# A change to a kernel

A Trainium2 kernel in Tile. Each change is traced through the code before it is run; then its result is given, and at the end why.

## The inputs

From the reference program:

~~~python
D_MODEL = 1024
BATCH = 1
SEQ = 512
DEPTH = 2
GRID_W = 64
CTX_LEN = 256
HEAD_DIM = 128
N_Q_HEADS = 8
N_KV_HEADS = 2
Q_PER_KV = N_Q_HEADS // N_KV_HEADS
ATTN_WIDTH = N_Q_HEADS * HEAD_DIM
KV_WIDTH = N_KV_HEADS * HEAD_DIM
ROPE_THETA = 10000.0
ROPE_AXIS_DIM = HEAD_DIM // 2
ROPE_FREQS = ROPE_AXIS_DIM // 2
Q_BLOCK = 128
SC_WIDTH = D_MODEL
SC_KERNEL = 3
CF_WIDTH = D_MODEL
CF_KERNEL = 31
N_BRANCHES = 3
D_FF = 4 * D_MODEL
NORM_EPS = 1e-6
LN_EPS = 1e-5
OFF_Q = 0
OFF_K = OFF_Q + ATTN_WIDTH
OFF_V = OFF_K + KV_WIDTH
OFF_SC = OFF_V + KV_WIDTH
OFF_CF = OFF_SC + 3 * SC_WIDTH
OFF_GATE = OFF_CF + 2 * CF_WIDTH
D_IN = OFF_GATE + N_BRANCHES * D_MODEL
kernel_name = "hybrid_gated_attn_shortconv_conformer_dit"
_first_inputs = setup_inputs
~~~

The reference program's inputs, by name, type and shape:

~~~text
x: float32 [1, 512, 1024]
c: float32 [1, 1024]
ctx: float32 [1, 256, 1024]
c_ctx: float32 [1024]
w_mod: float32 [2, 1024, 6144]
b_mod: float32 [2, 6144]
g_norm1: float32 [2, 1024]
g_norm2: float32 [2, 1024]
w_in: float32 [2, 1024, 9728]
q_gain: float32 [2, 128]
k_gain: float32 [2, 128]
w_attn_out: float32 [2, 1024, 1024]
w_sc_conv: float32 [2, 3, 1024]
w_sc_out: float32 [2, 1024, 1024]
w_cf_conv: float32 [2, 31, 1024]
b_cf_conv: float32 [2, 1024]
g_cf_ln: float32 [2, 1024]
b_cf_ln: float32 [2, 1024]
w_cf_out: float32 [2, 1024, 1024]
b_cf_out: float32 [2, 1024]
w_o: float32 [2, 1024, 1024]
w_mlp_in: float32 [2, 1024, 4096]
w_mlp_out: float32 [2, 4096, 1024]
g_final: float32 [1024]
~~~

## The kernel

This version passes the check below. Parts that the changes do not touch are left out, as marked.

~~~python
from contextlib import ExitStack
import concourse.bass as bass
import concourse.tile as tile
from concourse import mybir
F32 = mybir.dt.float32
F32R = mybir.dt.float32r
AF = mybir.ActivationFunctionType
ALU = mybir.AluOpType
AX = mybir.AxisListType
PSUM = bass.MemoryType.PSUM
DRAM = bass.MemoryType.DRAM
P = 128
D = 1024
KT = D // P
TL = 512
TC = 256
T = TL + TC
NB_L = TL // P
NB_C = TC // P
NB = NB_L + NB_C
DEPTH = 2
N_FF = 32
FF_CHUNK = 8
K_CF = 31
PAD = K_CF // 2
OFF_K, OFF_V, OFF_SC = 1024, 1280, 1536
OFF_CF, OFF_GATE = 4608, 6656
EPS = 1e-6
LN_EPS = 1e-5
N_A, N_X = 36, 12
N_RAW, N_SPLIT = 4, 4
LEAD = 6
TAPS = 4
Q_GAP = 2
MOD_LATE = 3
P_DVE = ()
CTX_FROM = 4
CTX_STEP = 2
V_LATE = 2
W_O_STEP = 5
N_IN_STEP = 2
def run_all(*gs):
    for g in gs:
        for _ in g:
            pass
class Backbone:
    def __init__(self, ctx, tc, ins, out):
        self.tc, self.nc, self.i, self.out = tc, tc.nc, ins, out
        self.const = ctx.enter_context(tc.tile_pool(name="const", bufs=1))
        self.act = ctx.enter_context(tc.tile_pool(name="act", bufs=1))
        self.small = ctx.enter_context(tc.tile_pool(name="small", bufs=1))
        self.psa = ctx.enter_context(tc.tile_pool(name="psa", bufs=2, space=PSUM))
        self.phase = None
        self.psum_phase(4, 0)
        self.dram = ctx.enter_context(tc.tile_pool(name="dram", bufs=1, space=DRAM))
        self.bg = []
        self.lo_engine = tc.nc.vector
        self.n = 0
    def A(self, cols=T, dt=F32):
        return self.act.tile([P, cols], dt, name="ta", tag="A", bufs=N_A)
    def W(self, tag, bufs, shape, dt=F32):
        return self.act.tile([P] + shape, dt, name=tag, tag=tag, bufs=bufs)
    def X(self, cols=D, dt=F32):
        return self.act.tile([P] + (cols if isinstance(cols, list) else [cols]), dt, name="tx", tag="X", bufs=N_X)
    def st(self, cols=8):
        return self.small.tile([P, cols], F32, name="st", tag="st", bufs=24)
    def PA(self):
        return self.psa.tile([P, 1024], F32, name="pa", tag="pa")
    def PB(self):
        return self.psb.tile([P, 512], F32, name="pb", tag="pb")
    def PV(self):
        return self.psv.tile([P, 1024], F32, name="pv", tag="pv")
    def psum_phase(self, n_b, n_v):
        if self.phase is not None:
            self.phase.close()
        self.phase = ExitStack()
        self.psb = self.phase.enter_context(self.tc.tile_pool(name="psb", bufs=n_b, space=PSUM))
        if n_v:
            self.psv = self.phase.enter_context(self.tc.tile_pool(name="psv", bufs=n_v, space=PSUM))
    def spill(self, shape):
        self.n += 1
        return self.dram.tile(shape, F32, name=f"spill{self.n}")
    def step(self, n=1):
        for _ in range(n):
            for g in list(self.bg):
                if next(g, None) is None:
                    self.bg.remove(g)
    def drain(self, g):
        while g in self.bg:
            if next(g, None) is None:
                self.bg.remove(g)
    def unit(self, src, shape):
        return self.halves(self.load(src, shape), shape)
    def load(self, src, shape):
        nc = self.nc
        raw = self.W("wraw", N_RAW, shape)
        if isinstance(src, list):
            for k, part in enumerate(src):
                nc.sync.dma_start(out=raw[:, k].rearrange("p (s c) -> p s c", s=2), in_=part)
        else:
            nc.sync.dma_start(out=raw, in_=src)
        return raw
    def halves(self, raw, shape):
        nc = self.nc
        hi = self.W("whi", N_SPLIT, shape, F32R)
        nc.scalar.copy(hi, raw)
        lo = self.W("wlo", N_SPLIT, shape, F32R)
        self.lo_engine.tensor_tensor(lo, raw, hi.bitcast(F32), op=ALU.subtract)
        return hi, lo
    def w_cols(self, w, c0):
        return self.unit(w[:, c0:c0 + P].rearrange("(k p) c -> p k c", p=P), [KT, P])
    def w_rows(self, w, r0, c0, cols):
        per = 1024 // cols
        got = []
        for u in range(KT // per):
            r = r0 + u * per * P
            hi, lo = self.unit(w[r:r + per * P, c0:c0 + cols].rearrange("(k p) c -> p k c", p=P), [per, cols])
            got += [(hi[:, k], lo[:, k]) for k in range(per)]
        return got
    def split(self, src, hi, lo, eng=None, act=True):
        nc = self.nc
        if act:
            nc.scalar.copy(hi, src)
        else:
            nc.vector.tensor_copy(hi, src)
        (eng or nc.gpsimd).tensor_tensor(lo, src, hi.bitcast(F32), op=ALU.subtract)
    def mm3(self, ps, ah, al, bh, bl, start, stop):
        nc = self.nc
        nc.tensor.matmul(ps, ah, bh, start=start, stop=False)
        nc.tensor.matmul(ps, al, bh, start=False, stop=False)
        nc.tensor.matmul(ps, ah, bl, start=False, stop=stop)
    def gemm_fm(self, w, c0, act, segs):
        ws = self.w_cols(w, c0)
        ps = self.PA()
        self.fm(ps, ws, act, segs)
        self.step()
        return ps
    def fm(self, ps, ws, act, segs):
        for s, e in segs:
            for k in range(KT):
                self.mm3(ps[:, s:e], ws[0][:, k], ws[1][:, k], act[k][0][:, s:e], act[k][1][:, s:e],
                         k == 0, k == KT - 1)
    def gemm_tm(self, ps, ws, act, b):
        c = slice(b * P, (b + 1) * P)
        for k in range(KT):
            self.mm3(ps, act[k][0][:, c], act[k][1][:, c], ws[k][0], ws[k][1], k == 0, k == KT - 1)
    def setup(self):
        nc, i, c = self.nc, self.i, self.const
        self.ident = c.tile([P, P], F32, name="ident")
        nc.sync.dma_start(out=self.ident, in_=i["ident"])
        self.nhalf = c.tile([P, 8], F32, name="nhalf")
        nc.gpsimd.memset(self.nhalf, -0.5)
        rows = self.X(P)
        nc.sync.dma_start(out=rows[0:KT], in_=i["c"][0].rearrange("(k p) -> k p", p=P))
        nc.sync.dma_start(out=rows[KT:2 * KT], in_=i["c_ctx"].rearrange("(k p) -> k p", p=P))
        ps = self.PB()
        nc.tensor.transpose(ps[:, 0:2 * KT], rows[0:2 * KT], self.ident[0:2 * KT, 0:2 * KT])
        sg = self.st(2 * KT)
        nc.scalar.activation(sg, ps[:, 0:2 * KT], AF.Sigmoid)
        self.cs = c.tile([P, KT, 32], F32, name="cs")
        nc.vector.memset(self.cs, 0.0)
        for r in range(2):
            nc.vector.tensor_tensor(self.cs[:, :, r:r + 1], ps[:, r * KT:(r + 1) * KT][:, :, None],
                                    sg[:, r * KT:(r + 1) * KT][:, :, None], op=ALU.mult)
        self.ones = c.tile([P, 2, 32], F32, name="ones")
        nc.gpsimd.memset(self.ones, 0.0)
        for b in range(2):
            nc.gpsimd.memset(self.ones[:, b, b:b + 1], 1.0)
        self.mc = [c.tile([P, 2, 48], F32, name=f"mc{l}") for l in range(DEPTH)]
        self.cols = {}
        self.scale = [c.tile([P, 2, 2, KT], F32, name=f"scale{l}") for l in range(DEPTH)]
        self.gates = {}
        self.sums = {}
    def setup_cols(self, l):
        nc, i = self.nc, self.i
        names = ["g_norm1", "g_norm2", "b_cf_conv", "g_cf_ln", "b_cf_ln", "b_cf_out"]
        self.cols[l] = self.small.tile([P, 336], F32, name="cols", tag="cols", bufs=1)
        rows = self.X(P)
        nc.scalar.dma_start(out=rows[72:88], in_=i["b_mod"][l, 0:2 * D].rearrange("(k p) -> k p", p=P))
        for n, name in enumerate(names):
            nc.scalar.dma_start(out=rows[n * KT:(n + 1) * KT], in_=i[name][l].rearrange("(k p) -> k p", p=P))
        nc.scalar.dma_start(out=rows[48:72], in_=i["w_sc_conv"][l].rearrange("t (k p) -> (t k) p", p=P))
        yield True
        wc = i["w_cf_conv"][l].rearrange("t (k p) -> (t k) p", p=P)
# ... lines 185 to 188 left out
        for parts in (((rows, 88, 0),), ((ra, 124, 88), (rb, 124, 212))):
            ps = self.PA() if l == 0 else self.PB()
            for r, n, o in parts:
                nc.tensor.transpose(ps[:, o:o + n], r[0:n], self.ident[0:n, 0:n])
            c0, c1 = parts[0][2], o + n
            nc.vector.tensor_copy(self.cols[l][:, c0:c1], ps[:, c0:c1])
            yield True
        self.col = {name: (lambda k, n=n, l=l: self.cols[l][:, n * KT + k:n * KT + k + 1])
                    for n, name in enumerate(names)}
        self.col["sc"] = lambda t, k, l=l: self.cols[l][:, 48 + t * KT + k:49 + t * KT + k]
        self.col["cf"] = lambda t, k, l=l: self.cols[l][:, 88 + t * KT + k:89 + t * KT + k]
    def first_modulation(self, q):
        nc, i = self.nc, self.i
        raws = []
        for k in range(KT):
            raw = self.A(512)
            src = i["w_mod"][0, k * P:(k + 1) * P, 0:2 * D].rearrange("p (s c) -> p s c", s=2)
            nc.sync.dma_start(out=raw.rearrange("p (s c) -> p s c", s=2), in_=src[:, :, q * 256:(q + 1) * 256])
            raws.append(raw)
        yield True
        pa = self.PA()
        for k in range(KT):
            g = k % 4
            nc.tensor.matmul(pa[32 * g:32 * g + 32, 0:512], self.cs[:, k], raws[k], start=k < 4, stop=k >= KT - 4)
        del raws, raw
        rows = self.A(512)
        nc.vector.tensor_copy(rows, pa[:, 0:512])
        yield True
        for j in range(4):
            nc.tensor.transpose(pa[:, 512 + j * P:512 + (j + 1) * P], rows[:, j * P:(j + 1) * P], self.ident)
        parts = pa[:, 512:1024].rearrange("p (s k g c) -> p s k c g", s=2, k=2, g=4)
        o = slice(2 * q, 2 * q + 2)
        for s in range(2):
            to = self.mc[0][:, :, s * KT:(s + 1) * KT][:, :, o].rearrange("p b k -> p k b")
            nc.vector.tensor_reduce(out=to, in_=parts[:, s, :, 0:2], axis=AX.X, op=ALU.add)
            bias = self.cols[0][:, 72 + s * KT:72 + (s + 1) * KT][:, o]
            nc.vector.tensor_tensor(to, to, bias[:, :, None].broadcast_to([P, 2, 2]), op=ALU.add)
        nc.vector.scalar_tensor_tensor(self.scale[0][:, 0, :, o].rearrange("p b k -> p k b"), to, 1.0,
                                       self.cols[0][:, o][:, :, None].broadcast_to([P, 2, 2]),
                                       op0=ALU.add, op1=ALU.mult)
        yield True
    def bias_rows(self, l, r):
        nc = self.nc
        mrow = self.small.tile([P, 512], F32, name="mrow", tag="mrow", bufs=1)
        nc.gpsimd.memset(mrow, 0.0)
        for g in range(4):
            c0 = r * 2048 + g * 512
            nc.sync.dma_start(out=mrow[32 * g:32 * g + 2],
                              in_=self.i["b_mod"][l:l + 1, c0:c0 + 512].broadcast_to([2, 512]))
        return mrow
    def modulation_apart(self, l, r, nb):
        nc, i = self.nc, self.i
        mrow = self.bias_rows(l, r)
        for h in range(2):
            c0 = r * 2048 + h * 1024
            acc = [self.X() for _ in range(nb)]
            for k in range(KT):
                raw = self.W("wraw", N_RAW, [1024])
                nc.sync.dma_start(out=raw, in_=i["w_mod"][l, k * P:(k + 1) * P, c0:c0 + 1024])
                for b in range(nb):
                    c = self.cs[:, k, b:b + 1]
                    if k == 0:
                        nc.scalar.activation(acc[b], raw, AF.Copy, scale=c)
                    else:
                        nc.vector.scalar_tensor_tensor(acc[b], raw, c, acc[b], op0=ALU.mult, op1=ALU.add)
                yield True
            yield True
            yield True
            ps = self.PB()
            for b in range(nb):
                for g in range(2):
                    at = 32 * (2 * h + g)
                    nc.tensor.matmul(ps[at:at + 32], self.ones[:, b], acc[b][:, g * 512:(g + 1) * 512],
                                     start=b == 0, stop=b == nb - 1)
            o = slice(64 * h, 64 * h + 64)
            nc.vector.tensor_tensor(mrow[o], ps[o], mrow[o], op=ALU.add)
            del acc
        yield from self.modulation_out(l, r, mrow)
    def modulation_out(self, l, r, mrow):
        nc = self.nc
        if r > 0:
            self.gates[l, r] = self.spill([2, D])
            for h in range(2):
                row = 32 * (h if r == 1 else 2 + h)
                nc.sync.dma_start(out=self.gates[l, r][:, h * 512:(h + 1) * 512], in_=mrow[row:row + 2])
        for _ in range(MOD_LATE):
            yield True
        pt = self.PB()
        for j in range(4):
            nc.tensor.transpose(pt[:, j * P:(j + 1) * P], mrow[:, j * P:(j + 1) * P], self.ident)
        for b in range(2):
            nc.vector.tensor_copy(
                self.mc[l][:, b, r * 16:(r + 1) * 16].rearrange("p (g j) -> p j g", j=4),
                pt.rearrange("p (j g c) -> p j g c", j=4, c=32)[:, :, :, b])
        yield True
    def norm_scale(self, l, which):
        nc = self.nc
        for b in range(2):
            c0 = 8 if which == 0 else 32
            nc.vector.scalar_tensor_tensor(self.scale[l][:, which, b], self.mc[l][:, b, c0:c0 + 8], 1.0,
                                           self.cols[l][:, which * KT:(which + 1) * KT], op0=ALU.add, op1=ALU.mult)
    def gate_rows(self, l, r, nb):
        got = []
        for b in range(nb):
            t = self.small.tile([P, D], F32, name="gt", tag="gt", bufs=2)
            self.nc.sync.dma_start(out=t, in_=self.gates[l, r][b:b + 1, :].broadcast_to([P, D]))
            got.append(t)
        return got
    def rstd(self, ss, n, mul, add):
        nc = self.nc
        m, r = self.st(), self.st()
        nc.gpsimd.tensor_scalar(out=m[:, 0:n], in0=ss, scalar1=mul, scalar2=add, op0=ALU.mult, op1=ALU.add)
        nc.gpsimd.tensor_tensor(r[:, 0:n], m[:, 0:n], self.nhalf[:, 0:n], op=ALU.pow)
        return r[:, 0:n]
    def half_square(self, b, x, h):
        nc = self.nc
        o = slice(h * 512, (h + 1) * 512)
        ss = self.sums.pop(b, None)
        at = 0 if ss is None else 2
        if at == 0:
            ss = self.sums[b] = self.st()
        nc.scalar.activation(self.A(512), x[:, o], AF.Square, accum_out=ss[:, at:at + 1])
        if at == 0:
            nc.gpsimd.tensor_scalar(out=ss[:, 1:2], in0=ss[:, 0:1], scalar1=1.0, scalar2=D * EPS,
                                    op0=ALU.mult, op1=ALU.add)
            return None
        nc.gpsimd.tensor_scalar(out=ss[:, 3:4], in0=ss[:, 2:3], scalar1=ss[:, 1:2], scalar2=1.0 / D,
                                op0=ALU.add, op1=ALU.mult)
        nc.gpsimd.tensor_tensor(ss[:, 4:5], ss[:, 3:4], self.nhalf[:, 0:1], op=ALU.pow)
        return ss[:, 4:5]
    def modulate(self, l, which, b, xns, c0, hs, wide=False):
        nc = self.nc
        n = len(xns) * P
        for j in range(KT):
            if wide and j % (1024 // n) == 0:
                pa = self.PA()
            at = j % (1024 // n) * n
            ps = pa[:, at:at + n] if wide else self.PB()
            for q, xn in enumerate(xns):
                nc.tensor.transpose(ps[:, q * P:(q + 1) * P], xn[:, j * P:(j + 1) * P], self.ident)
            a = self.scale[l][:, which, b, j:j + 1]
            s0 = 0 if which == 0 else 24
            sh = self.mc[l][:, b, s0 + j:s0 + j + 1]
            hi, lo = hs[j]
            nc.scalar.activation(hi[:, c0:c0 + n], ps[:, 0:n], AF.Identity, bias=sh, scale=a)
            h = self.A(512)
            if j % 2:
                nc.scalar.activation(h[:, 0:n], ps[:, 0:n], AF.Identity, bias=sh, scale=a)
            else:
                nc.vector.tensor_scalar(out=h[:, 0:n], in0=ps[:, 0:n], scalar1=a, scalar2=sh, op0=ALU.mult, op1=ALU.add)
            nc.vector.tensor_tensor(lo[:, c0:c0 + n], h[:, 0:n], hi[:, c0:c0 + n].bitcast(F32), op=ALU.subtract)
            yield True
    def new_pairs(self, n=KT, cols=T):
        return [(self.A(cols, F32R), self.A(cols, F32R)) for _ in range(n)]
    def qk_gemm(self, ws, hs, p):
        nc = self.nc
        ps = self.PB()
        for b in range(2):
            self.gemm_tm(ps[:, b * 256:(b + 1) * 256], ws, hs, 2 * p + b)
        return ps
    def rotary_in(self, l):
        nc, i = self.nc, self.i
        gains, ropes = [], []
        for name in ("k_gain", "q_gain"):
            g = self.small.tile([P, P], F32, name="gain", tag="gain", bufs=2)
            nc.sync.dma_start(out=g, in_=i[name][l:l + 1, :].broadcast_to([P, P]))
            gains.append(g)
        for g in gains:
            rope = self.X(D)
            nc.sync.dma_start(out=rope, in_=i["rope"])
            ropes.append(rope)
        self.tables = gains, ropes
    def rotary(self):
        nc = self.nc
        for g, rope in zip(*self.tables):
            nc.vector.tensor_tensor(rope.rearrange("p (q d) -> p q d", d=P), rope.rearrange("p (q d) -> p q d", d=P),
                                    g[:, None, :].broadcast_to([P, 8, P]), op=ALU.mult)
    def w_qk(self, w, u):
        src = w[u * 256:(u + 1) * 256, 0:2 * D].rearrange("(k p) (s c) -> p k s c", p=P, s=2)
        return self.load([src[:, k, :, 0:256] for k in range(2)], [2, 512])
    def qk_halves(self, raw):
        hi, lo = self.halves(raw, [2, 512])
        return [(hi[:, k], lo[:, k]) for k in range(2)]
    def qk_gemm_all(self, ws, hs, coming):
        nc = self.nc
        ps = [self.PB() for _ in range(NB_L)]
        for k in range(KT):
            next(coming, None)
            for b in range(NB_L):
                c = slice(b * P, (b + 1) * P)
                self.mm3(ps[b], hs[k][0][:, c], hs[k][1][:, c], ws[k][0], ws[k][1], k == 0, k == KT - 1)
        return self.qk_out(ps[0:2]), self.qk_out(ps[2:4])
    def qk_out(self, ps, both=True):
        nc = self.nc
        tk, tq = self.X(512), self.X(512) if both else None
        for b in range(2):
            nc.scalar.copy(tk[:, b * 256:(b + 1) * 256], ps[b][:, 256:512])
            if both:
                nc.vector.tensor_copy(tq[:, b * 256:(b + 1) * 256], ps[b][:, 0:256])
        return tk, tq
    def qk_pair(self, ps, p, gain, rope, apart=False):
        nc = self.nc
        t, t2 = self.X(512) if apart else ps, self.X(512)
# ... lines 392 to 409 left out
    def to_heads(self, t, p, dst):
        nc = self.nc
        ps = self.PB()
        for h in range(2):
            for b in range(2):
                nc.tensor.transpose(ps[:, (2 * h + b) * P:(2 * h + b + 1) * P],
                                    t[:, (2 * b + h) * P:(2 * b + h + 1) * P], self.ident)
        for h in range(2):
            hi, lo = dst[h]
            o = slice(2 * p * P, (2 * p + 2) * P)
            self.split(ps[:, h * 256:(h + 1) * 256], hi[:, o], lo[:, o], eng=nc.vector)
    def attention(self, l, hs, full, coming):
        nc, i = self.nc, self.i
        w = i["w_in"][l]
        heads = []
        def later(keep):
            while len(heads) > keep:
                self.to_heads(*heads.pop(0))
        def key(t, p):
            t, ss = self.qk_pair(t, p, gains[0], ropes[0])
            r = self.rstd(ss[:, 0:4], 4, 1.0 / P, EPS)
            for q in range(4):
                nc.gpsimd.tensor_scalar(out=t[:, q * P:(q + 1) * P], in0=t[:, q * P:(q + 1) * P],
                                        scalar1=r[:, q:q + 1], scalar2=1.0, op0=ALU.mult, op1=ALU.mult)
            heads.append((t, p, kt))
        def query(g, t, p, apart=False):
            qt, qr = qs[g]
            t, ss = self.qk_pair(t, p, gains[1], ropes[1], apart)
            m = self.st()
            nc.gpsimd.tensor_scalar(out=m[:, 0:4], in0=ss[:, 0:4], scalar1=1.0, scalar2=P * EPS,
                                    op0=ALU.mult, op1=ALU.add)
            nc.gpsimd.tensor_tensor(qr[:, 2 * p:2 * p + 2].rearrange("p b h -> p (b h)"), m[:, 0:4],
                                    self.nhalf[:, 0:4], op=ALU.pow)
            heads.append((t, p, qt))
        def new_queries(g):
            qs[g] = self.new_pairs(2), self.small.tile([P, NB, 2], F32, name="qr", tag="qr", bufs=3)
        qs, probs = {}, {}
        ws = []
        coming = coming(ws)
# ... lines 449 to 451 left out
        gains, ropes = self.tables
        for p, (tk, tq) in enumerate(pairs):
            key(tk, p)
            query(0, tq, p)
        pa = self.PA()
        ps = [pa[:, 0:512], pa[:, 512:1024]]
        o = slice(0 if full else 256, 512)
        for k in range(KT):
            next(coming, None)
            for b in range(2):
                c = slice((NB_L + b) * P, (NB_L + b + 1) * P)
                self.mm3(ps[b][:, o], hs[k][0][:, c], hs[k][1][:, c], ws[k][0][:, o], ws[k][1][:, o],
                         k == 0, k == KT - 1)
        tk, tq = self.qk_out(ps, full)
        key(tk, 2)
        if full:
            query(0, tq, 2)
        vt = self.new_pairs(2)
        def v_heads():
            ws = self.w_rows(w, 0, OFF_V, 256)
            for p in range(3):
                ps = self.PB()
                for b in range(2):
                    blk = 2 * p + b
                    self.gemm_tm(ps[:, b * 256:(b + 1) * 256], ws, hs, blk)
                    hi, lo = vt[blk // 3]
                    o = slice((blk % 3) * 256, (blk % 3 + 1) * 256)
                    self.split(ps[:, b * 256:(b + 1) * 256], hi[:, o], lo[:, o], eng=nc.vector)
                later(len(heads) - 2 if p == 0 else 0)
                yield True
        spill = [self.spill([P, T]) for _ in range(8)]
        def queries(g):
            ws = self.w_rows(w, 0, g * 256, 256)
            new_queries(g)
            for p in range(3 if full else 2):
                query(g, self.qk_gemm(ws, hs, p), p, True)
                yield True
                for at in range(1, 4):
                    if at == Q_GAP:
                        later(0)
                    yield True
        def vslice(kb, kv):
            hi, lo = vt[kb // 3]
            o = slice((kb % 3) * 256 + kv * P, (kb % 3) * 256 + (kv + 1) * P)
            return hi[:, o], lo[:, o]
        def scores(n, part):
            h = n % 2
# ... lines 499 to 503 left out
            if part == 2:
                s = self.PB()
                w_ = TC
            for q in range(2):
# ... lines 508 to 534 left out
        def transposed(n, part, kb):
            first = 0 if part < 2 else NB_L
            pt = self.PB()
            for b in range(2):
                for q in range(2):
                    o = slice((kb + b - first) * P, (kb + b - first + 1) * P)
                    nc.tensor.transpose(pt[:, b * 256 + q * P:b * 256 + (q + 1) * P], probs[n, part][q][:, o], self.ident)
            pp = self.X(1024, F32R)
            self.split(pt, pp[:, 0:512], pp[:, 512:1024], eng=nc.vector)
            return pp
# ... lines 545 to 594 left out
        for _ in range(LEAD):
            score_item()
            next(vg, None)
        before = []
        for k, step in enumerate(steps):
# ... lines 600 to 605 left out
        for at in before:
            values(*at)
        return spill
    def cf_conv(self, l, k, u, n, dst, full):
        nc = self.nc
        v = self.X()
        c = self.col
        nc.scalar.activation(v[:, 0:n], u[:, 0:n], AF.Identity, bias=c["b_cf_conv"](k), scale=c["cf"](0, k))
        pv = self.PV()
        for t in range(1, K_CF):
            nc.vector.scalar_tensor_tensor((v if t == K_CF - 1 else pv)[:, 0:n], u[:, t:t + n], c["cf"](t, k),
                                           (v if t == 1 else pv)[:, 0:n], op0=ALU.mult, op1=ALU.add)
            if t % TAPS == 0:
                yield True
        self.bg.append(self.conv_out(k, v, dst, full))
    def conv_out(self, k, v, dst, full):
        nc = self.nc
        yield True
        yield True
        yield True
        nb = NB if full else NB_L
# ... lines 627 to 635 left out
        yield True
    def padded(self, ps, other, pad, full):
        nc = self.nc
        u = self.X()
        nc.gpsimd.memset(u[:, 0:pad], 0.0)
        nc.gpsimd.memset(u[:, pad + TL:2 * pad + TL], 0.0)
        nc.vector.tensor_tensor(u[:, pad:pad + TL], ps[:, 0:TL], other[:, 0:TL], op=ALU.mult)
        if full:
            nc.gpsimd.memset(u[:, 2 * pad + T:3 * pad + T], 0.0)
            nc.vector.tensor_tensor(u[:, 2 * pad + TL:2 * pad + T], ps[:, TL:T], other[:, TL:T], op=ALU.mult)
        return u
    def sigmoid(self, ps, n, dst=None):
        g = self.A() if dst is None else dst
        self.nc.scalar.activation(g[:, 0:n], ps[:, 0:n], AF.Sigmoid)
        return g
    def layer(self, l, hs, x_src, full, last, coming):
# ... lines 652 to 654 left out
        segs = ((0, TL), (TL, T)) if full else ((0, TL),)
        nb = NB if full else NB_L
        o_dram = self.attention(l, hs, full, coming)
        self.lo_engine = nc.gpsimd
# ... lines 659 to 673 left out
                def convs():
                    for kk in range(KT):
                        while len(conv) <= kk:
                            yield True
                        yield from self.cf_conv(l, kk, conv[kk][1], T + PAD if full else TL, v_dram, full)
# ... lines 679 to 710 left out
        self.lo_engine = nc.vector
        self.psum_phase(4, 0)
        zs = []
        def norm_conv():
            for b in range(nb):
                z = self.X()
                nc.sync.dma_start(out=z, in_=v_dram[:, b])
                bs = self.small.tile([P, 2, 6], F32, name="bs", tag="bs", bufs=4)
# ... lines 719 to 731 left out
        for k in range(KT):
# ... lines 733 to 736 left out
            nc.vector.tensor_tensor(g[:, 0:n], ps[:, 0:n], g[:, 0:n], op=ALU.mult)
            nc.gpsimd.tensor_tensor(t[:, 0:n], t[:, 0:n], g[:, 0:n], op=ALU.add)
            nc.sync.dma_start(out=mb[k][:, 0:n], in_=t[:, 0:n])
        self.drain(ln)
        ts = self.new_pairs()
        gs = []
        for k in range(KT):
            g, b_ = self.col["g_cf_ln"](k), self.col["b_cf_ln"](k)
            sg, t = self.A(), self.X(T)
            for s, e in segs:
                pt = self.PB()
                for b in range(s // P, e // P):
                    nc.tensor.transpose(pt[:, b * P - s:(b + 1) * P - s], zs[b][:, k * P:(k + 1) * P], self.ident)
                nc.scalar.activation(sg[:, s:e], pt[:, 0:e - s], AF.Sigmoid, bias=b_, scale=g)
                nc.vector.tensor_scalar(out=t[:, s:e], in0=pt[:, 0:e - s], scalar1=g, scalar2=b_,
                                        op0=ALU.mult, op1=ALU.add)
            nc.vector.tensor_tensor(t[:, 0:n], t[:, 0:n], sg[:, 0:n], op=ALU.mult)
            self.split(t[:, 0:n], ts[k][0][:, 0:n], ts[k][1][:, 0:n])
            gs.append(self.sigmoid(self.gemm_fm(w, OFF_GATE + 2 * D + k * P, hs, segs), n,
                                   self.A() if k < 2 else self.X(T)))
        ms = self.new_pairs()
        for k in range(KT):
            t = self.X(T)
            nc.sync.dma_start(out=t[:, 0:n], in_=mb[k][:, 0:n])
            ps = self.gemm_fm(i["w_cf_out"][l], k * P, ts, segs)
            nc.vector.scalar_tensor_tensor(gs[k][:, 0:n], ps[:, 0:n], self.col["b_cf_out"](k), gs[k][:, 0:n],
                                           op0=ALU.add, op1=ALU.mult)
            nc.gpsimd.tensor_tensor(t[:, 0:n], t[:, 0:n], gs[k][:, 0:n], op=ALU.add)
            self.split(t[:, 0:n], ms[k][0][:, 0:n], ms[k][1][:, 0:n], eng=nc.vector)
        self.drain(mods[1])
        gt = self.gate_rows(l, 1, 2 if full else 1)
        self.norm_scale(l, 1)
        xs = [None] * nb
        h2 = self.new_pairs()
        group = NB_L if full else 2
        xns = []
        part = iter(())
        orders = ((0, range(group)), (1, range(group)), (1, range(group, nb)), (0, range(group, nb)))
        for q, (h, blocks) in enumerate(orders):
            if q != 2:
                ws = self.w_rows(i["w_o"][l], 0, h * 512, 512)
            if q == 3:
                self.lo_engine = nc.gpsimd
            for b in blocks:
                if xs[b] is None:
                    xs[b] = self.X()
                    nc.sync.dma_start(out=xs[b], in_=x_src(b))
                ps = self.PB()
                self.gemm_tm(ps, ws, ms, b)
                for _ in range(W_O_STEP):
# ... lines 787 to 789 left out
                if r is not None:
                    xns.append(self.X())
                    nc.vector.tensor_scalar(out=xns[b], in0=xs[b], scalar1=r, scalar2=None, op0=ALU.mult)
                    if b == group - 1:
                        part = self.modulate(l, 1, 0, xns[:group], 0, h2, wide=True)
        run_all(part)
        part = self.modulate(l, 1, int(full), xns[group:], group * P, h2)
        gt = None
        hid = [None] * N_FF
        nxt = None
        def relu2(f, ps):
            hi, lo = self.new_pairs(1)[0]
            v = self.A()
            nc.vector.tensor_scalar(out=v[:, 0:n], in0=ps[:, 0:n], scalar1=0.0, scalar2=None, op0=ALU.max)
            nc.scalar.activation(hi[:, 0:n], v[:, 0:n], AF.Square)
            nc.vector.tensor_tensor(v[:, 0:n], v[:, 0:n], v[:, 0:n], op=ALU.mult)
            nc.gpsimd.tensor_tensor(lo[:, 0:n], v[:, 0:n], hi[:, 0:n].bitcast(F32), op=ALU.subtract)
            hid[f] = (hi, lo)
        def up(f):
            relu2(f, self.gemm_fm(i["w_mlp_in"][l], f * P, h2, segs))
        n_early = 2 if full else 4
        early = []
        for f in range(n_early):
            if full:
                ps = self.PA()
            else:
                if f % 2 == 0:
                    pa = self.PA()
                ps = pa[:, (f % 2) * 512:(f % 2 + 1) * 512]
            ws = self.w_cols(i["w_mlp_in"][l], f * P)
            self.fm(ps, ws, h2, ((0, group * P),))
            early.append((ps, ws))
            if full or f >= 2:
                for _ in range(KT // 2):
                    next(part, None)
        for f, (ps, ws) in enumerate(early):
            self.fm(ps, ws, h2, ((group * P, n),))
            relu2(f, ps)
        gt = self.gate_rows(l, 2, 2 if full else 1)
        if not last:
            nxt = self.ahead(l + 1)
            self.bg.append(nxt)
        else:
            gf = self.small.tile([P, D], F32, name="gt", tag="gt", bufs=2)
            nc.sync.dma_start(out=gf, in_=i["g_final"][None, :].broadcast_to([P, D]))
            self.g_final = gf
            self.ys = {}
        self.lo_engine = nc.vector
        for f in range(n_early, FF_CHUNK):
            up(f)
        for c in range(N_FF // FF_CHUNK):
# ... lines 841 to 843 left out
            else:
                self.drain(nxt)
            orders = ((0, range(nb)), (1, range(nb)))
            if end == N_FF:
                orders = ((0, range(group)), (1, range(group)), (1, range(group, nb)), (0, range(group, nb)))
            at = None
            for q, (h, blocks) in enumerate(orders):
                if h != at:
                    ws = self.w_rows(i["w_mlp_out"][l], c * FF_CHUNK * P, h * 512, 512)
                    at = h
                for b in blocks:
                    ps = self.PB()
                    self.gemm_tm(ps, ws, hid[c * FF_CHUNK:end], b)
                    self.step()
                    self.residual(xs[b], ps, gt[b >= NB_L], h)
                    for _ in range(N_IN_STEP):
                        next(part, None)
                    if end == N_FF:
                        self.finish(l, b, xs[b], h)
                        if not last and (b, h) == (group - 1, 1):
                            part = self.modulated_in(l + 1)
            for f in range(end + 1, min(end + FF_CHUNK, N_FF)):
                up(f)
    def finish(self, l, b, x, h):
        nc = self.nc
        o = slice(h * 512, (h + 1) * 512)
        if l == DEPTH - 1:
            first = b not in self.sums
# ... lines 872 to 874 left out
            r = self.half_square(b, x, h)
            (nc.gpsimd if first else nc.vector).tensor_tensor(y[:, o], x[:, o], self.g_final[:, o], op=ALU.mult)
            if first:
                return
            u = slice(512 - h * 512, 1024 - h * 512)
            nc.vector.tensor_scalar(out=y[:, o], in0=y[:, o], scalar1=r, scalar2=None, op0=ALU.mult)
            nc.scalar.activation(y[:, u], y[:, u], AF.Copy, scale=r)
            nc.sync.dma_start(out=self.out[0, b * P:(b + 1) * P, u], in_=y[:, u])
            nc.scalar.dma_start(out=self.out[0, b * P:(b + 1) * P, o], in_=y[:, o])
# ... lines 884 to 888 left out
    def modulated_in(self, l):
        if l > 0:
            self.norm_scale(l, 0)
        self.hs = self.new_pairs() if l > 0 else []
        self.lat = self.modulate(l, 0, 0, self.xns[:NB_L], 0, self.hs, wide=True)
        return self.lat
    def norm_in(self, b, x, xn, ps):
        nc = self.nc
        ss = self.st()
        nc.scalar.activation(ps, x, AF.Square, accum_out=ss[:, 0:1])
        r = self.rstd(ss[:, 0:1], 1, 1.0 / D, EPS)
        nc.vector.tensor_scalar(out=xn, in0=x, scalar1=r, scalar2=None, op0=ALU.mult)
        self.xns.append(xn)
    def ahead(self, l):
        cols = self.setup_cols(l)
        next(cols)
        next(cols)
        for _ in range(4):
            yield True
        yield from cols
        yield from self.mods_apart(l, range(3))
    def mods_apart(self, l, rounds):
        for r in rounds:
            yield from self.modulation_apart(l, r, 2 if r == 0 or l < DEPTH - 1 else 1)
    def residual(self, x, ps, gt, h):
        nc = self.nc
        t = self.A(512)
        o = slice(h * 512, (h + 1) * 512)
        nc.vector.tensor_tensor(t, ps, gt[:, o], op=ALU.mult)
        nc.vector.tensor_tensor(x[:, o], x[:, o], t, op=ALU.add)
    def run(self):
# ... lines 920 to 923 left out
        def read(blocks):
            xs = [self.X() for _ in blocks]
            for b, x in zip(blocks, xs):
                nc.sync.dma_start(out=x, in_=x_in(b))
            yield True
            for b, x in zip(blocks, xs):
                self.norm_in(b, x, x, self.X())
            yield True
        lat, self.read_ctx = read(range(NB_L)), read(range(NB_L, NB))
        self.first_cols = self.setup_cols(0)
        next(self.first_cols)
        next(lat)
        self.quarters = [self.first_modulation(q) for q in range(4)]
        self.qk_raws = []
        for q in range(2):
            self.qk_raws.append(self.w_qk(i["w_in"][0], q))
            next(self.quarters[q])
        next(lat)
        next(self.first_cols)
        self.keep = self.spill([TL, D])
        for l in range(DEPTH):
            last = l == DEPTH - 1
            x_src = x_in if l == 0 else (lambda b: self.keep[b * P:(b + 1) * P])
            if l == 0:
                self.modulated_in(l)
            self.layer(l, self.hs, x_src, not last, last, self.first_in if l == 0 else self.next_in)
    def ctx_in(self, l):
        part = self.modulate(l, 0, 1, self.xns[NB_L:], TL, self.hs, wide=True)
        self.xns = []
        return part
    def first_in(self, ws):
        w = self.i["w_in"][0]
        quarters, raws = self.quarters, self.qk_raws
        ws += self.qk_halves(raws[0])
        next(quarters[0])
        next(self.first_cols)
        next(quarters[0])
        for q in range(4):
            if q < 2:
                raws.append(self.w_qk(w, q + 2))
                next(quarters[q + 2])
            if q == 1:
                next(self.read_ctx)
                self.rotary_in(0)
            self.hs += self.new_pairs(2)
            next(self.lat)
            next(self.lat)
            if q < 3:
                ws += self.qk_halves(raws[q + 1])
                next(quarters[q + 1])
            else:
                next(self.read_ctx)
                ctx = self.ctx_in(0)
                next(ctx)
                next(ctx)
            yield True
            if q < 3:
                next(quarters[q + 1])
            else:
                self.rotary()
                run_all(self.first_cols)
            yield True
        for _ in ctx:
            yield True
    def next_in(self, ws):
        l = DEPTH - 1
        raws = [self.w_qk(self.i["w_in"][l], u) for u in range(KT // 2)]
        self.rotary_in(l)
        for raw in raws:
            ws += self.qk_halves(raw)
        self.rotary()
        ctx = self.ctx_in(l)
        for k in range(KT):
            for _ in range(4 if k == 0 else 1):
                next(self.lat, None)
            for _ in range(CTX_STEP if k >= CTX_FROM else 0):
                next(ctx, None)
            yield True
        for _ in ctx:
            yield True
NAMES = ["x", "c", "ctx", "c_ctx", "w_mod", "b_mod", "g_norm1", "g_norm2", "w_in", "q_gain", "k_gain",
         "w_attn_out", "w_sc_conv", "w_sc_out", "w_cf_conv", "b_cf_conv", "g_cf_ln", "b_cf_ln",
         "w_cf_out", "b_cf_out", "w_o", "w_mlp_in", "w_mlp_out", "g_final"]
def shape_constants():
    import numpy as np
    import jax.numpy as jnp
    rows = TL // 64
    row = jnp.repeat(jnp.arange(rows), 64)
    col = jnp.tile(jnp.arange(64), rows)
    pos = jnp.stack([row, col], axis=-1).astype(jnp.float32)
# ... lines 1014 to 1018 left out
    rope = np.concatenate([c.transpose(1, 0, 2).reshape(P, 512), s.transpose(1, 0, 2).reshape(P, 512)], axis=1)
    return {"ident": np.eye(P, dtype=np.float32), "rope": np.ascontiguousarray(rope.astype(np.float32))}
def kernel(**inputs):
    import numpy as np
    import concourse.bacc as bacc
    from concourse.bass_utils import run_bass_kernel_spmd
    nc = bacc.Bacc("TRN2", target_bir_lowering=False, num_devices=1, dynamic_dma_scratch_size=1024)
    arrays, ins = {}, {}
    given = {name: np.ascontiguousarray(inputs[name]) for name in NAMES}
    given.update(shape_constants())
    for name, a in given.items():
        arrays[f"in_{name}"] = a
        ins[name] = nc.dram_tensor(f"in_{name}", a.shape, mybir.dt.from_np(a.dtype), kind="ExternalInput").ap()
    out = nc.dram_tensor("out_0", (1, TL, D), F32, kind="ExternalOutput").ap()
# ... lines 1033 to 1038 left out
~~~

## The check

Each version is built for the chip and then run in the instruction-level simulator with its race detector on. The run must end, and the outputs must be finite and agree with the reference within bounds. A version can fail by a data race, a semaphore race, a deadlock, NaN or inf, wrong values, a read of memory that it has not written, or a refusal by the build. The simulator fills memory that was never written with NaN and refuses most reads of bytes that still belong to an earlier tile. Tile gives a tile its slot at its first write; tiles of one tag take their slots in the order in which the code first writes them, while other ready work may be reordered; a deadlock over slots is found when the kernel is built. The race detector takes semaphore waits and drains, with what follows from them, as order. Queue order serves between TensorE's matmuls and transposes, except in the row-tile case below; on another engine it does not order a compute instruction's write after an earlier compute instruction's read, whatever the distance. It also counts as data races, when nothing orders them, two engines on one PSUM bank and 32-partition quadrant, reads included; two matmuls from different row tiles of one tiling mode into one bank and quadrant; and two Pool instructions in which different Q7 cores both read or both write the same 16 partitions, the cores being counted from each operand's start partition. A wait on an engine's compute instruction covers its earlier compute instructions. Most reads of SBUF or PSUM bytes last written under another tensor's name are refused, padding included.

## Change 1, to the kernel above

~~~diff
--- before.py
+++ after.py
@@ -31,7 +31,7 @@
 N_RAW, N_SPLIT = 4, 4
 LEAD = 6
 TAPS = 4
-Q_GAP = 2
+Q_GAP = 3
 MOD_LATE = 3
 P_DVE = ()
 CTX_FROM = 4
@@ -39,6 +39,7 @@
 V_LATE = 2
 W_O_STEP = 5
 N_IN_STEP = 2
+N_WARM = 56
 def run_all(*gs):
     for g in gs:
         for _ in g:
@@ -128,7 +129,7 @@
         nc = self.nc
         nc.tensor.matmul(ps, ah, bh, start=start, stop=False)
         nc.tensor.matmul(ps, al, bh, start=False, stop=False)
-        nc.tensor.matmul(ps, ah, bl, start=False, stop=stop)
+        self.last_pe = nc.tensor.matmul(ps, ah, bl, start=False, stop=stop)
     def gemm_fm(self, w, c0, act, segs):
         ws = self.w_cols(w, c0)
         ps = self.PA()
@@ -144,6 +145,10 @@
         c = slice(b * P, (b + 1) * P)
         for k in range(KT):
             self.mm3(ps, act[k][0][:, c], act[k][1][:, c], ws[k][0], ws[k][1], k == 0, k == KT - 1)
+    def keep_warm(self, n):
+        ps = self.PB()
+        for _ in range(n):
+            self.nc.tensor.transpose(ps[:, 0:P], self.ident, self.ident)
     def setup(self):
         nc, i, c = self.nc, self.i, self.const
         self.ident = c.tile([P, P], F32, name="ident")
@@ -155,6 +160,7 @@
         nc.sync.dma_start(out=rows[KT:2 * KT], in_=i["c_ctx"].rearrange("(k p) -> k p", p=P))
         ps = self.PB()
         nc.tensor.transpose(ps[:, 0:2 * KT], rows[0:2 * KT], self.ident[0:2 * KT, 0:2 * KT])
+        self.keep_warm(N_WARM)
         sg = self.st(2 * KT)
         nc.scalar.activation(sg, ps[:, 0:2 * KT], AF.Sigmoid)
         self.cs = c.tile([P, KT, 32], F32, name="cs")
@@ -215,7 +221,8 @@
         nc.vector.tensor_copy(rows, pa[:, 0:512])
         yield True
         for j in range(4):
-            nc.tensor.transpose(pa[:, 512 + j * P:512 + (j + 1) * P], rows[:, j * P:(j + 1) * P], self.ident)
+            self.last_pe = nc.tensor.transpose(pa[:, 512 + j * P:512 + (j + 1) * P], rows[:, j * P:(j + 1) * P],
+                                               self.ident)
         parts = pa[:, 512:1024].rearrange("p (s k g c) -> p s k c g", s=2, k=2, g=4)
         o = slice(2 * q, 2 * q + 2)
         for s in range(2):
@@ -239,6 +246,7 @@
     def modulation_apart(self, l, r, nb):
         nc, i = self.nc, self.i
         mrow = self.bias_rows(l, r)
+        held = []
         for h in range(2):
             c0 = r * 2048 + h * 1024
             acc = [self.X() for _ in range(nb)]
@@ -254,15 +262,23 @@
                 yield True
             yield True
             yield True
-            ps = self.PB()
-            for b in range(nb):
-                for g in range(2):
-                    at = 32 * (2 * h + g)
-                    nc.tensor.matmul(ps[at:at + 32], self.ones[:, b], acc[b][:, g * 512:(g + 1) * 512],
-                                     start=b == 0, stop=b == nb - 1)
-            o = slice(64 * h, 64 * h + 64)
-            nc.vector.tensor_tensor(mrow[o], ps[o], mrow[o], op=ALU.add)
+            held += acc
             del acc
+            if len(held) == 2:
+                ps = self.PB()
+                for a, t in enumerate(held):
+                    for g in range(2):
+                        at = 32 * (2 * a + g)
+                        nc.tensor.matmul(ps[at:at + 32], self.ones[:, a if nb == 2 else 0],
+                                         t[:, g * 512:(g + 1) * 512], start=True, stop=True)
+                held = []
+                del t
+                if nb == 2:
+                    o = slice(64 * h, 64 * h + 64)
+                    for b in range(2):
+                        nc.vector.tensor_tensor(mrow[o], ps[64 * b:64 * b + 64], mrow[o], op=ALU.add)
+                else:
+                    nc.vector.tensor_tensor(mrow, ps, mrow, op=ALU.add)
         yield from self.modulation_out(l, r, mrow)
     def modulation_out(self, l, r, mrow):
         nc = self.nc
@@ -330,7 +346,7 @@
             s0 = 0 if which == 0 else 24
             sh = self.mc[l][:, b, s0 + j:s0 + j + 1]
             hi, lo = hs[j]
-            nc.scalar.activation(hi[:, c0:c0 + n], ps[:, 0:n], AF.Identity, bias=sh, scale=a)
+            self.last_act = nc.scalar.activation(hi[:, c0:c0 + n], ps[:, 0:n], AF.Identity, bias=sh, scale=a)
             h = self.A(512)
             if j % 2:
                 nc.scalar.activation(h[:, 0:n], ps[:, 0:n], AF.Identity, bias=sh, scale=a)
@@ -373,8 +389,9 @@
         nc = self.nc
         ps = [self.PB() for _ in range(NB_L)]
         for k in range(KT):
-            next(coming, None)
             for b in range(NB_L):
+                if b % 2 == 0:
+                    next(coming, None)
                 c = slice(b * P, (b + 1) * P)
                 self.mm3(ps[b], hs[k][0][:, c], hs[k][1][:, c], ws[k][0], ws[k][1], k == 0, k == KT - 1)
         return self.qk_out(ps[0:2]), self.qk_out(ps[2:4])
@@ -477,7 +494,6 @@
                     hi, lo = vt[blk // 3]
                     o = slice((blk % 3) * 256, (blk % 3 + 1) * 256)
                     self.split(ps[:, b * 256:(b + 1) * 256], hi[:, o], lo[:, o], eng=nc.vector)
-                later(len(heads) - 2 if p == 0 else 0)
                 yield True
         spill = [self.spill([P, T]) for _ in range(8)]
         def queries(g):
@@ -761,7 +777,7 @@
             ps = self.gemm_fm(i["w_cf_out"][l], k * P, ts, segs)
             nc.vector.scalar_tensor_tensor(gs[k][:, 0:n], ps[:, 0:n], self.col["b_cf_out"](k), gs[k][:, 0:n],
                                            op0=ALU.add, op1=ALU.mult)
-            nc.gpsimd.tensor_tensor(t[:, 0:n], t[:, 0:n], gs[k][:, 0:n], op=ALU.add)
+            (nc.gpsimd if k < KT - 1 else nc.vector).tensor_tensor(t[:, 0:n], t[:, 0:n], gs[k][:, 0:n], op=ALU.add)
             self.split(t[:, 0:n], ms[k][0][:, 0:n], ms[k][1][:, 0:n], eng=nc.vector)
         self.drain(mods[1])
         gt = self.gate_rows(l, 1, 2 if full else 1)
@@ -775,8 +791,6 @@
         for q, (h, blocks) in enumerate(orders):
             if q != 2:
                 ws = self.w_rows(i["w_o"][l], 0, h * 512, 512)
-            if q == 3:
-                self.lo_engine = nc.gpsimd
             for b in blocks:
                 if xs[b] is None:
                     xs[b] = self.X()
@@ -800,31 +814,42 @@
         def relu2(f, ps):
             hi, lo = self.new_pairs(1)[0]
             v = self.A()
-            nc.vector.tensor_scalar(out=v[:, 0:n], in0=ps[:, 0:n], scalar1=0.0, scalar2=None, op0=ALU.max)
+            if isinstance(ps, tuple):
+                for p_, (s, e) in zip(ps, segs):
+                    nc.vector.tensor_scalar(out=v[:, s:e], in0=p_[:, 0:e - s], scalar1=0.0, scalar2=None, op0=ALU.max)
+            else:
+                nc.vector.tensor_scalar(out=v[:, 0:n], in0=ps[:, 0:n], scalar1=0.0, scalar2=None, op0=ALU.max)
             nc.scalar.activation(hi[:, 0:n], v[:, 0:n], AF.Square)
             nc.vector.tensor_tensor(v[:, 0:n], v[:, 0:n], v[:, 0:n], op=ALU.mult)
             nc.gpsimd.tensor_tensor(lo[:, 0:n], v[:, 0:n], hi[:, 0:n].bitcast(F32), op=ALU.subtract)
             hid[f] = (hi, lo)
         def up(f):
             relu2(f, self.gemm_fm(i["w_mlp_in"][l], f * P, h2, segs))
-        n_early = 2 if full else 4
+        n_early = 3 if full else 4
         early = []
         for f in range(n_early):
-            if full:
-                ps = self.PA()
+            if full and f < 2:
+                pa = self.PA()
+                ps, whole = (pa[:, 0:TL], pa[:, TL:T]), pa
+            elif full:
+                ps = whole = self.PB(), self.PB()
             else:
                 if f % 2 == 0:
                     pa = self.PA()
-                ps = pa[:, (f % 2) * 512:(f % 2 + 1) * 512]
+                whole = pa[:, (f % 2) * 512:(f % 2 + 1) * 512]
+                ps = whole, whole
             ws = self.w_cols(i["w_mlp_in"][l], f * P)
-            self.fm(ps, ws, h2, ((0, group * P),))
-            early.append((ps, ws))
-            if full or f >= 2:
+            self.fm(ps[0], ws, h2, ((0, group * P),))
+            early.append((ps, whole, ws))
+            if f >= n_early - 2:
                 for _ in range(KT // 2):
                     next(part, None)
-        for f, (ps, ws) in enumerate(early):
-            self.fm(ps, ws, h2, ((group * P, n),))
-            relu2(f, ps)
+        for f, (ps, whole, ws) in enumerate(early):
+            for k in range(KT):
+                o = slice(group * P, n)
+                self.mm3(ps[1][:, 0:n - TL] if full else ps[1][:, o], ws[0][:, k], ws[1][:, k],
+                         h2[k][0][:, o], h2[k][1][:, o], k == 0, k == KT - 1)
+            relu2(f, whole)
         gt = self.gate_rows(l, 2, 2 if full else 1)
         if not last:
             nxt = self.ahead(l + 1)
@@ -854,7 +879,7 @@
                 for b in blocks:
                     ps = self.PB()
                     self.gemm_tm(ps, ws, hid[c * FF_CHUNK:end], b)
-                    self.step()
+                    self.step(2 if c == 0 else 1)
                     self.residual(xs[b], ps, gt[b >= NB_L], h)
                     for _ in range(N_IN_STEP):
                         next(part, None)
@@ -954,6 +979,7 @@
     def first_in(self, ws):
         w = self.i["w_in"][0]
         quarters, raws = self.quarters, self.qk_raws
+        after = lambda ins: self.tc.issue_after(ins.ins)
         ws += self.qk_halves(raws[0])
         next(quarters[0])
         next(self.first_cols)
@@ -966,22 +992,30 @@
                 next(self.read_ctx)
                 self.rotary_in(0)
             self.hs += self.new_pairs(2)
-            next(self.lat)
-            next(self.lat)
-            if q < 3:
-                ws += self.qk_halves(raws[q + 1])
-                next(quarters[q + 1])
-            else:
-                next(self.read_ctx)
+            with after(self.last_pe):
+                next(self.lat)
+                next(self.lat)
+            if q == 3:
+                with after(self.last_act):
+                    next(self.read_ctx)
                 ctx = self.ctx_in(0)
                 next(ctx)
                 next(ctx)
             yield True
+            yield True
             if q < 3:
-                next(quarters[q + 1])
+                with after(self.last_act):
+                    ws += self.qk_halves(raws[q + 1])
+                with after(self.last_pe):
+                    next(quarters[q + 1])
+            else:
+                run_all(self.first_cols)
+            yield True
+            if q < 3:
+                with after(self.last_pe):
+                    next(quarters[q + 1])
             else:
                 self.rotary()
-                run_all(self.first_cols)
             yield True
         for _ in ctx:
             yield True
@@ -998,6 +1032,7 @@
                 next(self.lat, None)
             for _ in range(CTX_STEP if k >= CTX_FROM else 0):
                 next(ctx, None)
+            yield True
             yield True
         for _ in ctx:
             yield True
~~~

### Trace

1. The diff, hunk by hunk.
 - `Q_GAP` goes from 2 to 3, and `N_WARM = 56` is new.
 - `mm3` keeps its last matmul in `self.last_pe`.
 - `keep_warm` adds 56 transposes into one "pb" tile (one bank), called in `setup`.
 - `first_modulation` keeps its last transpose in `last_pe`.
 - `modulation_apart` gathers two "X" accumulators, writes four PSUM quadrants, and adds to `mrow`.
 - `modulate` keeps `last_act`.
 - `qk_gemm_all` advances `coming` twice per k.
 - `v_heads` loses its `later(...)`.
 - The last `ms` addition moves to VectorE, and `lo_engine` is no longer switched at q == 3.
 - `relu2` and the early MLP take a third unit in two "pb" tiles when full.
 - `step` runs twice per block for c == 0.
 - `first_in` gains two yields per q and `issue_after`; `next_in` gains one yield per k.

2. `keep_warm`: `transpose(ps[:, 0:P], self.ident, self.ident)` reads `ident`, loaded by DMA earlier in `setup`. The output is 128 fp32 columns in one bank, and nothing reads it. The other open "pb" tile holds the transposed rows, so two of four slots are in use. All 56 writes are on TensorE with one full tile position, where queue order counts. This closes.

3. `modulation_apart`, nb = 2, h = 0. `held` has 2 entries, so for a = 0, 1 and g = 0, 1 the outputs start at partitions 0, 32, 64, 96. `self.ones[:, a]` has a one only in column a, so the sum for batch a lands in row 64a + 32g + a and the other rows of each quadrant become zero. The two additions take `ps[0:64]`, then `ps[64:128]`, into `mrow[0:64]`. Row 32g + b gets batch b, which is where `modulation_out` looks (row 32g, two rows). For h = 1 the target is `mrow[64:128]`.

4. Is `tensor_tensor(mrow[o], ps[64 * b:64 * b + 64], mrow[o])` legal with starts 64 and 0? The Trainium skill's VectorE page limits instructions with two SBUF inputs in different quadrants; here one input is PSUM and only one is SBUF. Output and SBUF input start together. Each start=True matmul owns its own quadrants, and the PSUM page makes `has_written` clearing local to bank and quadrant, so the four groups do not disturb each other.

5. nb = 1: h = 0 leaves one accumulator in `held`; h = 1 makes two. Then a stands for h, `ones[:, 0]` is used, and rows 0, 32, 64, 96 carry sums. `tensor_tensor(mrow, ps, mrow)` reads 128 written partitions. Two "X" slots are held, as in a nb = 2 round. This occurs only in `ahead(1)`, rounds 1 and 2, after a nb = 2 round 0, so the "X" peak does not rise.

6. `first_in` trips. Call 1 (k = 0, b = 0): `ws[0:2]`, quarter 0 finished, `hs[0:2]`, and `lat` j = 0, 1. Call 2 (b = 2) only passes the second yield. Call 3 (k = 1, b = 0): `ws[2:4]` and quarter 1 matmuls. Call 4: quarter 1 transposes and `mc`. Call 5 (k = 2, b = 0): `hs[2:4]` and `lat` j = 2, 3, with quarter 1's scale present. Middle, call 9 (k = 4): `hs[4:6]`, while `ws[4:6]` came at call 7. Call 13 (k = 6): `hs[6:8]`, context norm and ctx j = 0, 1. Call 15 finishes `first_cols`; call 16 runs `rotary`. Every `hs[k]`, `ws[k]` exists before its matmul.

7. After 16 calls the context loop receives j = 2 at k = 0, up to j = 7 at k = 5, before each needed `hs[k]` context column. "pa" slots: the context tile for j = 0..3 and `first_cols` or the GEMM's `pa` make two at once, and j = 4 comes after j = 3's reads. The four "pb" slots are all taken by `qk_gemm_all`, and nothing in calls 1 to 16 asks for another, since `first_cols` uses `PA` at l == 0.

8. Could `issue_after` form a cycle? The first use follows `next(quarters[0])`, whose transposes set `last_pe`; `last_act` is set by `next(self.lat)` before its first use. Every edge points to an instruction traced earlier, so code order itself satisfies all edges. "A" at q = 1 holds two quarters' 16 raws plus 8 `hs` tiles and transients, under 36. Closed.

9. `next_in` yields twice per k, giving 16 yields. ctx gets 2 steps at k = 4..7, eight in all. The alternating empty calls match `if b % 2 == 0`.

10. Early MLP, full. f = 0, 1 take both "pa" slots, with the context half in `pa[:, 512:768]`, its own bank. f = 2 writes one "pb" tile; the second is first written in the later loop. `part` runs 4 steps at f = 1 and 4 at f = 2, all eight, before the context matmuls; its "pb" tiles have at least two free slots. `self.mm3(ps[1][:, 0:n - TL], ...)` writes 256 columns, and `relu2` reads `p_[:, 0:512]` and `p_[:, 0:256]`. Three weight pairs fit four slots. Not full: `ps[1][:, 256:512]` follows a finished group in the same bank, whose sums stay since only bits are cleared.

11. `step(2 if c == 0 else 1)` only advances `nxt` sooner; `mrow`, "cols" and "X" are asked for in the same order within that generator. "X": six `xs`, two accumulators and the three column tiles make 11 of 12. The last `ms` addition on VectorE has three SBUF operands with partition 0 starts. Keeping `lo_engine` on VectorE changes an engine only.

12. The removed `later(len(heads) - 2 if p == 0 else 0)`. `heads` gets six entries (five when not full) in `key` and `query`. With fewer than two entries the old line would have popped an empty list, so it did flush something in the passing kernel. Does anything else run `to_heads` before scores read `kt` and `qt`? `queries` calls `later(0)` at `at == Q_GAP`; with 3 that is still inside `range(1, 4)`. The LEAD loop calls `score_item()` before `next(vg, None)`, so unless the left-out stretch (with `values`, `score_item` and the creation of `vg`) flushes `heads`, the first scores meet unwritten tiles. Those lines are left out and cannot settle it. No printed line shows a score preceding every flush, so the suspicion remains as uncertainty and not as a finding.

13. With Q_GAP = 3 each query's transposes come one yield later but before the next p or the end of `queries(g)`. Each entry keeps its "X" tile one step longer; consumers sit in left-out lines.

14. Weighing: every printed change closes in shape, slot count and order. The riskiest item is the removed flush, whose replacement cannot be seen; a failure there would be a read of unwritten `kt` or `qt`. The riskiest new access is the shifted PSUM read into `mrow`, closed by `ps[64 * b:64 * b + 64]` being the sole PSUM input. The forecast is a pass, with reserve for step 12.

Verdict before the run: it passes the check (chance of passing: 64 in 100).

### Result

The version passed the check. It also gave the right result on a Trainium2 chip.

## Why change 1 passed

A near version deadlocked:

~~~text
DeadlockException: Deadlock detected!
Tile whi_20170 (needed by I-20171, InstTensorCopy from kernel.py::107) is waiting for a slot of tag 'whi' (without tag= or offset=, a tile's tag is its name) of pool 'act' (bufs=4); all of that tag's slots are held by whi_20048, whi_20078, whi_20109, whi_20139.
Tile wraw_20551 (needed by I-20552, InstDMACopy from kernel.py::102) is waiting for a slot of tag 'wraw' (without tag= or offset=, a tile's tag is its name) of pool 'act' (bufs=4); all of that tag's slots are held by wraw_20168, wraw_20227, wraw_20475, wraw_20513.
If the tiles on a line above must be live at the same time, raise bufs= for their tag or give some of them another tag.
[cut]
~~~

From that version to this one:

~~~diff
--- before.py
+++ after.py
@@ -826,5 +826,5 @@
         def up(f):
             relu2(f, self.gemm_fm(i["w_mlp_in"][l], f * P, h2, segs))
-        n_early = 3 if full else 6
+        n_early = 3 if full else 4
         early = []
         for f in range(n_early):
@@ -834,11 +834,8 @@
             elif full:
                 ps = whole = self.PB(), self.PB()
-            elif f < 4:
+            else:
                 if f % 2 == 0:
                     pa = self.PA()
                 whole = pa[:, (f % 2) * 512:(f % 2 + 1) * 512]
-                ps = whole, whole
-            else:
-                whole = self.PB()
                 ps = whole, whole
             ws = self.w_cols(i["w_mlp_in"][l], f * P)
~~~

Easiest place to break: the early MLP units, which keep each weight pair from the first `self.fm(ps[0], ws, ...)` until the later `self.mm3`. `early.append((ps, whole, ws))` holds one `whi` and one `wlo` per unit, and `N_SPLIT` gives each tag 4 slots. `n_early = 3 if full else 4` keeps three or four pairs live, so the limit is met exactly when not full.

The near version had `6` there. Its message shows it: the tile `whi_20170` waits with all four slots held, likely by the first four early units. They are released only by the second loop. That loop reads columns of `h2` written by `part`, which advances only at `f >= n_early - 2`, so at f = 4 and 5 in the near version, since the diff leaves that line untouched. Since tiles of one tag are first written in code order, the `self.PB()` tile of f = 4 also had to be written before `part`'s own "pb" tiles, which closes the cycle. The waiting `wraw` tile then looks like a consequence.

With 4, `part` runs its eight steps at f = 2 and 3 without a fifth pair. The slot count comes from the code, the held slots from the message.

The trace in hindsight. The forecast was right. Step 10 comes nearest to deciding it, but counts only the full case ("Three weight pairs fit four slots"). The not-full case holds four pairs in four slots, which is the tight one, and it was never counted. Step 12 rested on left-out lines; the pass settles that the removed `later(...)` did no harm, without showing which line flushes `heads`. Step 13 rested on left-out consumers as well. The chip run agrees with the pass.

To carry over. When a loop keeps weight tiles for a second pass, count the kept tiles per tag against `bufs` in every branch, and check whether their release depends on work that comes after the next tile of that tag.
